# A change to a kernel

A Trainium2 kernel in Tile for eight cores. Each change is traced through the code before it is run; then its result is given, and at the end why.

## The inputs

From the reference program:

~~~python
D_MODEL = 1024
BATCH = 1
SEQ = 512
DEPTH = 1
SSD_D_INNER = 1024
SSD_HEAD_DIM = 64
SSD_HEADS = SSD_D_INNER // SSD_HEAD_DIM
SSD_GROUPS = 2
SSD_STATE = 128
SSD_CONV = 4
SSD_CHUNK = 128
SSD_CONV_DIM = SSD_D_INNER + 2 * SSD_GROUPS * SSD_STATE
ATTN_HEAD_DIM = 128
ATTN_HEADS_PER_GROUP = 4
DILATED_GROUPS = ((128, 1), (512, 4), (2048, 16))
ATTN_HEADS = ATTN_HEADS_PER_GROUP * len(DILATED_GROUPS)
ATTN_WIDTH = ATTN_HEADS * ATTN_HEAD_DIM
ATTN_OUT_WIDTH = ATTN_HEADS_PER_GROUP * ATTN_HEAD_DIM
POOL_WINDOWS = (2, 4, 8, 16)
POOL_WIDTH = 1024
POOL_GROUP_WIDTH = POOL_WIDTH // len(POOL_WINDOWS)
N_BRANCHES = 3
D_FF = 4 * D_MODEL
EPS = 1e-6
IN_SIZES = (SSD_D_INNER, SSD_CONV_DIM, SSD_HEADS, ATTN_WIDTH, ATTN_WIDTH, ATTN_WIDTH, POOL_WIDTH, N_BRANCHES * D_MODEL)
IN_WIDTH = SSD_D_INNER + SSD_CONV_DIM + SSD_HEADS + 3 * ATTN_WIDTH + POOL_WIDTH + N_BRANCHES * D_MODEL
kernel_name = "hybrid_ssd_dilattn_pool_gated"
_drawn_inputs = setup_float32
def setup_float32(seed: int = 0) -> dict:
    key = jax.random.key(0)
    ks = jax.random.split(key, 24)
    n = jax.random.normal
    L, D = DEPTH, D_MODEL
    u01 = jax.random.uniform(ks[9], (L, SSD_HEADS))
    dt0 = jnp.exp(u01 * (math.log(0.1) - math.log(0.001)) + math.log(0.001))
    return {
        "x": n(ks[0], (BATCH, SEQ, D), jnp.float32),
        "c": n(ks[1], (BATCH, D), jnp.float32),
        "w_ada": n(ks[2], (L, D, 6 * D)) * D ** -0.5,
        "b_ada": n(ks[3], (L, 6 * D)) * 0.01,
        "norm1_w": 1.0 + 0.05 * n(ks[4], (L, D)),
        "norm2_w": 1.0 + 0.05 * n(ks[5], (L, D)),
        "w_in": n(ks[6], (L, D, IN_WIDTH)) * D ** -0.5,
        "conv_w": n(ks[7], (L, SSD_CONV, SSD_CONV_DIM)) * SSD_CONV ** -0.5,
        "conv_b": n(ks[8], (L, SSD_CONV_DIM)) * 0.01,
        "dt_bias": dt0 + jnp.log(-jnp.expm1(-dt0)),
        "a_log": jnp.log(jax.random.uniform(ks[10], (L, SSD_HEADS), minval=1.0, maxval=16.0)),
        "d_skip": 1.0 + 0.05 * n(ks[11], (L, SSD_HEADS)),
        "ssd_norm_w": 1.0 + 0.05 * n(ks[12], (L, SSD_D_INNER)),
        "w_ssd_out": n(ks[13], (L, SSD_D_INNER, D)) * SSD_D_INNER ** -0.5,
        "q_norm_w": 1.0 + 0.05 * n(ks[14], (L, ATTN_HEAD_DIM)),
        "k_norm_w": 1.0 + 0.05 * n(ks[15], (L, ATTN_HEAD_DIM)),
        "w_attn_out": n(ks[16], (L, ATTN_OUT_WIDTH, D)) * ATTN_OUT_WIDTH ** -0.5,
        "w_pool_mix": n(ks[17], (L, len(POOL_WINDOWS), POOL_GROUP_WIDTH, POOL_GROUP_WIDTH)) * POOL_GROUP_WIDTH ** -0.5,
        "pool_scale": 1.0 + 0.05 * n(ks[18], (L, POOL_WIDTH)),
        "w_pool_out": n(ks[19], (L, POOL_WIDTH, D)) * POOL_WIDTH ** -0.5,
        "w_out": n(ks[20], (L, D, D)) * D ** -0.5,
        "w_ff1": n(ks[21], (L, D, D_FF)) * D ** -0.5,
        "w_ff2": n(ks[22], (L, D_FF, D)) * D_FF ** -0.5,
    }
def setup_float32(seed=0):
    import zlib
    import numpy as np
    out = dict(_drawn_inputs(seed))
    spreads = {}
    factors = {'b_ada': 3.101,
     'conv_b': 8.0,
     'd_skip': 7.707,
     'ssd_norm_w': 3.972,
     'q_norm_w': 8.0,
     'k_norm_w': 8.0,
     'pool_scale': 3.813}
    for name, (base, spread) in spreads.items():
        noise = np.random.default_rng([zlib.crc32(name.encode()), seed]).standard_normal(out[name].shape)
        drawn = base * np.exp(spread * noise) if base else spread * noise
        out[name] = __import__('jax').numpy.asarray(drawn.astype(out[name].dtype))
    for name, factor in factors.items():
        out[name] = (out[name] * factor).astype(out[name].dtype)
    return out
def setup_inputs():
    return {k: jnp.asarray(v).astype(jnp.bfloat16) for k, v in setup_float32(0).items()}
~~~

## The kernel

This version passes the check below. Parts that the changes do not touch are left out, as marked.

~~~python
import math
import ml_dtypes
import numpy as np
import concourse.bass as bass
from concourse import mybir
BF = mybir.dt.bfloat16
F32 = mybir.dt.float32
A = mybir.AluOpType
AF = mybir.ActivationFunctionType
AX = mybir.AxisListType
RG = [list(range(8))]
EPS = 1e-6
# ... lines 13 to 19 stand in the diff
        return [start ** (i + 1) for i in range(k)]
# ... lines 21 to 45 stand in the diff
    t = np.arange(128)[None, :]
    for r in range(8):
        w = 2 ** (r // 2 + 1)
        inw = (s <= t) & (s > t - w)
        cnt = np.minimum(t + 1, w)
        out[r, :, 0:128] = inw / cnt - (s == t)
        out[r, :, 128:256] = inw / w - (s == t)
        t16 = np.arange(16)[None, :]
        out[r, :, 256:272] = ((s - 128) > t16 - w) / w
    return out.astype(ml_dtypes.bfloat16)
def kernel(tc, ins, outs):
    nc = tc.nc
    PE, DVE, ACT, POOL, SP = nc.tensor, nc.vector, nc.scalar, nc.gpsimd, nc.sync
    def dbg(name, ap):
        if DBG is not None and name in DBG:
            d = nc.dram_tensor(name, list(ap.shape), ap.dtype)
            SP.dma_start(d[:], ap)
    ident_np = np.eye(128, dtype=np.float32)
    sidx = np.arange(128)
    tri_np = (sidx[:, None] <= sidx[None, :]).astype(np.float32)
    cf = nc.inline_tensor(np.ascontiguousarray(np.concatenate([tri_np, ident_np], 1)), name="cf32")
    cb = nc.inline_tensor(np.ascontiguousarray(np.concatenate(
        [ident_np, np.where(tri_np > 0, 0.0, NEG)], 1).astype(ml_dtypes.bfloat16)), name="cbf16")
    sel_np = np.zeros((24, 12, 128), np.float32)
    for j in range(8):
        sel_np[[j, j + 8, j + 16], j] = 1.0
# ... lines 72 to 78 stand in the diff
    hi = pid // 2
    par = pid % 2
    bcs = hi % 2
    def dep(a, b, sync=True):
        cls = mybir.DependencyClass.Sync if sync else mybir.DependencyClass.NoSync
        tc.add_manual_dep(a.ins, b.ins.name, mybir.DependencyInfo(cls, mybir.DependencyReason.DATA), reason="order")
    with tc.sbuf_pool(name="sb", bufs=1) as sb, \
            tc.psum_pool(name="ps", bufs=6) as ps, tc.psum_pool(name="ps2", bufs=1) as ps2, \
            nc.allow_non_contiguous_dma(reason="small"), nc.allow_low_precision(reason="bf16"), \
            tc.manual_schedule(engines={mybir.EngineType.PE, mybir.EngineType.DVE, mybir.EngineType.Activation}):
        def pst(dtype=F32, n=512):
            return ps.tile([128, n], dtype, name="pst", tag="pst")
        c_sb = sb.tile([128, 8], BF, name="c_sb")
# ... lines 92 to 110 stand in the diff
            return w4[:, slot * 1024:(slot + 1) * 1024].rearrange("p (k n) -> p k n", k=8)
        w_dt = sb.tile([128, 8, 2], BF, name="w_dt")
        SP.dma_start(w_dt[:], wv[:, :, bass.ds(pid * 2 + 2560, 2)])
        w_bc = w4s(0)
        SP.dma_start(w_bc, wv[:, :, bass.ds(g * 128 + bcs * 256 + 2048, 128)])
        dtp_sb = sb.tile([128, 2, 2], BF, name="dtp_sb")
        SP.dma_start(dtp_sb[:, 0, :], ins["dt_bias"][0, bass.ds(pid * 2, 2)].partition_broadcast(128))
        SP.dma_start(dtp_sb[:, 1, :], ins["a_log"][0, bass.ds(pid * 2, 2)].partition_broadcast(128))
        cf_sb = sb.tile([128, 256], F32, name="cf_sb")
# ... lines 120 to 133 stand in the diff
        sel = sb.tile([24, 12, 128], BF, name="sel")
        SP.dma_start(sel[:], csel[:].rearrange("p (j m) -> p j m", j=12))
        ACT.preload_act_table_set("natural_log_exp_and_others")
        eps_sb = sb.tile([128, 1], F32, name="eps_sb")
        DVE.memset(eps_sb[:], EPS)
        nhalf = sb.tile([128, 12], F32, name="nhalf")
        DVE.memset(nhalf[:], -0.5)
        phalf = sb.tile([128, 4], F32, name="phalf")
# ... lines 142 to 149 left out
        DVE.memset(bcw[:, :, 0:3], 0.0)
        def gather(out, in_, pat, stream):
            with tc.collective(replica_groups=RG, shared_outs=[out], sems=1, stream=stream) as cc:
                (recv,) = cc.sems
                kw = {"rearrange": pat} if "R p S" in pat.split("->")[0] else {"repeat": pat}
                cc.remote_dma_broadcast_einops(out, in_, remote_sem=recv, **kw)
                cc.wait_inc(recv, 16, acquire=[out])
        GP = "R p f -> S p R f"
# ... lines 158 to 164 stand in the diff
        DVE.tensor_scalar(ce[:], ce[:], 1.0, None, op0=A.add)
        cr = sb.tile([128, 8], F32, name="cr")
# ... lines 167 to 219 stand in the diff
            dep(i_, modA_i if len(lds) < w else lds[len(lds) - w])
            lds.append(i_)
        def wload(name, off, slot=None):
            if slot is None:
                t = sb.tile([128, 8, 128], BF, name=name)[:]
            else:
                t = w4s(slot)
            ld(t, wv[:, :, bass.ds(off, 128)])
            return t
        w_xs = wload("w_xs", pid * 128 + 1024, 1)
        w_qkv = sb.tile([128, 8, 9, 128], BF, name="w_qkv", tag="t_qkv")
# ... lines 231 to 258 stand in the diff
            ld(w_f1[:, kk * 4:kk * 4 + 4], f1v[:, kk * 4:kk * 4 + 4, bass.ds(pid * 512, 512)])
        w_f2 = sb.tile([128, 4, 1024], BF, name="w_f2")
        for jj in range(2):
            ld(w_f2[:, jj * 2:jj * 2 + 2], ins["w_ff2"][0, bass.ds(pid * 512 + jj * 256, 256), :].rearrange("(j p) n -> p j n", p=128))
        hT = sb.tile([128, 8, 512], BF, name="hT", tag="t_hT")
        al1 = sb.tile([128, 8], F32, name="al1")
        mflat = mods[:].rearrange("p r t -> p (r t)")
        DVE.scalar_tensor_tensor(al1[:], mflat[:, 8:16], 1.0, colsA[:, 48:56], op0=A.add, op1=A.mult)
        for k in range(8):
            src = tps[k // 2][:, (k % 2) * 512:(k % 2) * 512 + 512]
            if k not in (2, 4, 6):
                DVE.tensor_scalar(hT[:, k], src, al1[:, k:k + 1], mflat[:, k:k + 1], op0=A.mult, op1=A.add)
# ... lines 271 to 284 stand in the diff
                PE.matmul(dt_ps[:, t * 2:t * 2 + 2], lhsT=hT[:, k, t * 128:(t + 1) * 128], rhs=w_dt[:, k, :],
                          start=k == 0 and t == 0, stop=k == 7, skip_group_check=True)
        cols = sb.tile([128, 17], F32, name="cols")
        DVE.tensor_copy(cols[:, 0:4], colsB[:, bass.ds(pid, 4, step=12)])
        DVE.tensor_copy(cols[:, 12:13], colsB[:, bass.ds(pid + 48, 1)])
        DVE.tensor_copy(cols[:, 13:15], colsB[:, bass.ds(g + 56, 2, step=2)])
        hcb = sb.tile([128, 3], F32, name="hcb")
        DVE.tensor_scalar(hcb[:], cols[:, 12:15], 0.5, None, op0=A.mult)
        cdiag = sb.tile([128, 12, 128], BF, name="cdiag")
        for j in range(4):
            DVE.tensor_scalar(cdiag[:, j], identb, cols[:, j:j + 1], None, op0=A.mult)
        dtr = sb.tile([128, 4, 2], F32, name="dtr")
        DVE.tensor_tensor(dtr[:], dt_ps[:, 0:8].rearrange("p (t h) -> p t h", h=2),
                          dtp_sb[:, 0:1, :].broadcast_to([128, 4, 2]), op=A.add)
        dta = sb.tile([128, 4, 2], F32, name="dta")
        DVE.tensor_scalar(dta[:], dtr[:], 0.0, -1.0, op0=A.max, op1=A.mult)
        DVE.scalar_tensor_tensor(dta[:], dta[:], 2.0, dtr[:], op0=A.mult, op1=A.add)
        ACT.activation(dta[:], dta[:], AF.Exp)
        ACT.activation(dta[:], dta[:], AF.Ln, bias=1.0)
        ACT.preload_act_table_set("exp_and_others")
        dt = sb.tile([128, 4, 2], F32, name="dt")
        DVE.scalar_tensor_tensor(dt[:], dtr[:], 0.0, dta[:], op0=A.max, op1=A.add)
        dtA = sb.tile([128, 2, 4], F32, name="dtA")
        DVE.scalar_tensor_tensor(dtA[:].rearrange("p h t -> p t h"), dt[:], -1.0, nA[:].unsqueeze(1).broadcast_to([128, 4, 2]),
                                 op0=A.mult, op1=A.mult)
        dbg("d_dt", dt[:])
        def projT(w):
            p_ = pst()
            for k in range(8):
                PE.matmul(p_[:], lhsT=w[:, k], rhs=hT[:, k], start=k == 0, stop=k == 7)
            return p_
        def conv(win, j0):
            cp = pst()
            for k in range(4):
                PE.matmul(cp[:], lhsT=cdiag[:, j0 + k], rhs=win[:, k:k + 512], start=k == 0, stop=k == 3)
            return cp
        def silu1(cp, ci):
            th = sb.tile([128, 512], BF, name=f"th{ci}", tag="th", bufs=3)
            ACT.activation(th[:], cp[:], AF.Tanh, scale=0.5, bias=hcb[:, ci:ci + 1])
            return th
        def silu2(cp, th, out, ci):
            DVE.tensor_scalar(th[:], th[:], 0.5, 0.5, op0=A.mult, op1=A.add)
            DVE.scalar_tensor_tensor(out, cp[:], cols[:, 12 + ci:13 + ci], th[:], op0=A.add, op1=A.mult)
        xsT = sb.tile([128, 512], BF, name="xsT")
        BT = sb.tile([128, 512], BF, name="BT")
# ... lines 330 to 336 stand in the diff
        ACT.copy(xw[:, 3:515], p_[:])
        ac_ps = pst()
        PE.matmul(ac_ps[:, 0:8], lhsT=tri, rhs=dtA[:].rearrange("p h t -> p (h t)"), start=True, stop=True)
        cpx = conv(xw, 0)
        acum = sb.tile([128, 8], F32, name="acum")
        DVE.tensor_copy(acum[:], ac_ps[:, 0:8])
        ac3 = sb.tile([128, 24], BF, name="ac3")
        acr = sb.tile([128, 8], F32, name="acr")
        DVE.tensor_copy(ac3[:, 0:8], acum[:])
        DVE.tensor_tensor(acr[:], acum[:], ac3[:, 0:8], op=A.subtract)
        DVE.tensor_copy(ac3[:, 8:16], acr[:])
        DVE.tensor_tensor(ac3[:, 16:24], acr[:], ac3[:, 8:16], op=A.subtract)
# ... lines 349 to 355 stand in the diff
        dbg("d_xsT", xsT[:])
        payk = sb.tile([128, 512], BF, name="payk")
        qT = sb.tile([128, 2, 3, 128], BF, name="qT")
        kT = sb.tile([128, 2, 2, 128], BF, name="kT")
        v_sb = sb.tile([128, 2, 2, 128], BF, name="v_sb")
        def proj3(j, r2):
            pj = pst()
            for k in range(8):
                PE.matmul(pj[:, 0:384], lhsT=hT[:, k, bass.ds(par + 2 * r2, 128, step=4)],
# ... lines 365 to 371 left out
        def qk_sq(j, r2):
            ACT.activation(sqt[j][:, r2 * 3:r2 * 3 + 3].rearrange("p a b -> p (a b)"), pq[j, r2][:, 0:384], AF.Square)
        def qk_red(j, r2):
            DVE.tensor_reduce(s6[j][:, r2 * 3:r2 * 3 + 3], sqt[j][:, r2 * 3:r2 * 3 + 3], axis=AX.X, op=A.add)
        def qk_pow(j):
            DVE.tensor_scalar(s6[j][:], s6[j][:], 1.0 / 128, EPS, op0=A.mult, op1=A.add)
            POOL.tensor_tensor(r6[j][:], s6[j][:], nhalf[:, 0:6], op=A.pow)
        def qk_nrm(j):
            for r2 in range(2):
                DVE.tensor_tensor(qkn[j][:, r2 * 3:r2 * 3 + 3], pq[j, r2][:, 0:384].rearrange("p (a b) -> p a b", a=3),
                                  r6[j][:, r2 * 3:r2 * 3 + 3].unsqueeze(2).broadcast_to([128, 3, 128]), op=A.mult)
        def qk_tr(j):
            tp = pst(BF, 1024)
            for m in range(6):
                PE.transpose(tp[:, m * 128:(m + 1) * 128], qkn[j][:, m], identb)
            return tp
        PE.transpose(act_ps[0:24, 0:128], ac3[:], identb)
# ... lines 389 to 398 left out
        for m in range(2):
            for q in range(2):
                DVE.tensor_copy(
                    bcw[:, m, 3:515].rearrange("p (a r q) -> p q r a", r=2, q=2)[:, q],
                    evb[:, bass.ds(g * 4 + (2 * m + q), 1), :].squeeze(1).rearrange("p (r a) -> p r a", r=2))
        ACT.activation(eac[:].rearrange("p h t l -> p (h t l)"), ab_ps[:].rearrange("p h t l -> p (h t l)"), AF.Exp)
# ... lines 405 to 418 left out
        ACT.activation(wd[:], wd[:], AF.Exp)
        ACT.activation(cd[:], cd[:], AF.Exp)
        for h in range(2):
            PE.matmul(ab_ps[:, h], lhsT=acT[:, 1], rhs=sel[:, h * 4:h * 4 + 4], start=False, stop=False, skip_group_check=True)
            PE.matmul(ab_ps[:, h], lhsT=identb, rhs=maskneg.unsqueeze(1).broadcast_to([128, 4, 128]), start=False, stop=True,
# ... lines 424 to 427 left out
        dbg("d_BT", BT[:])
        dbg("d_CT", CT[:])
        ACT.activation(dec[:].rearrange("p h t l -> p (h t l)"), ab_ps[:].rearrange("p h t l -> p (h t l)"), AF.Exp)
# ... lines 431 to 434 left out
        DVE.tensor_scalar(qT[:].rearrange("p r m a -> p (r m a)"), tpq[:, 0:768], wqk[:], None, op0=A.mult)
        qk_red(1, 0)
        tx = pst(BF, 1024)
        for t in range(4):
            PE.transpose(tx[:, t * 128:(t + 1) * 128], xsT[:, t * 128:(t + 1) * 128], identb)
        for t in range(3):
            PE.transpose(tx[:, 512 + t * 128:512 + (t + 1) * 128], BT[:, t * 128:(t + 1) * 128], identb)
# ... lines 442 to 447 left out
        ACT.copy(Brow[:].rearrange("p a b -> p (a b)"), tx[:, 512:896])
        cbt = sb.tile([128, 512], BF, name="cbt", tag="th", bufs=3)
        ACT.copy(cbt[:], cbt_ps[:])
# ... lines 451 to 464 left out
        ACT.copy(payk[:, 256:384], pv0[:, 0:128])
        ACT.copy(payk[:, 0:256].rearrange("p (r a) -> p r a", r=2), t3[:, :, 0])
        gather(evkv[:, 0], payk[:, 0:256], GP, "k")
        ACT.copy(v_sb[:, 0].rearrange("p a b -> p (a b)"), pv0[:, 128:384])
        ACT.copy(kT[:], t3[:, :, 1:3])
        ACT.copy(payk[:, 384:512], pv1[:, 0:128])
        gather(evkv[:, 1], payk[:, 256:512], GP, "v")
        ACT.copy(v_sb[:, 1].rearrange("p a b -> p (a b)"), pv1[:, 128:384])
# ... lines 473 to 483 left out
        ACT.copy(H[:, 0], st_ps[:, 0:128])
        for t in (1, 2):
            for h in range(2):
                DVE.scalar_tensor_tensor(H[:, t, h * 64:(h + 1) * 64], H[:, t - 1, h * 64:(h + 1) * 64], cd[:, h * 4 + t:h * 4 + t + 1],
                                         st_ps[:, t * 128 + h * 64:t * 128 + (h + 1) * 64], op0=A.mult, op1=A.add)
        ACT.copy(Hb[:], H[:])
# ... lines 490 to 492 left out
        ACT.activation(thz[:], pz[:], AF.Tanh, scale=0.5)
        DVE.scalar_tensor_tensor(zs[:], thz[:], 1.0, pz[:], op0=A.add, op1=A.mult)
# ... lines 495 to 505 left out
        DVE.scalar_tensor_tensor(yf[:], xsT[:], dskf[:], y_ps[:], op0=A.mult, op1=A.add)
        DVE.tensor_tensor(yb[:], yf[:], zs[:], op=A.mult)
        dbg("d_yb", yb[:])
        ysq = sb.tile([128, 512], BF, name="ysq", tag="th", bufs=3)
        ACT.activation(ysq[:], yb[:], AF.Square)
        oT = sb.tile([128, 256], BF, name="oT")
        mx = [sb.tile([128, 1], F32, name=f"mx{r2}") for r2 in range(2)]
        nmx = [sb.tile([128, 1], F32, name=f"nmx{r2}") for r2 in range(2)]
        sm = [sb.tile([128, 1], F32, name=f"sm{r2}") for r2 in range(2)]
        rv = [sb.tile([128, 1], F32, name=f"rv{r2}") for r2 in range(2)]
        scs = [sb.tile([128, 768], F32, name=f"sc{r2}", tag="sqsc", bufs=2) for r2 in range(2)]
        prs = [sb.tile([128, 768], BF, name=f"pr{r2}", tag="qp", bufs=2) for r2 in range(2)]
        pTs = [sb.tile([128, 6, 128], BF, name=f"pT{r2}", tag="pT", bufs=2) for r2 in range(2)]
        def att_scores(r2):
            sc_ps = ps2.tile([128, 1024], F32, name="sc_ps", tag="big")
            for gi in range(2):
                PE.matmul(sc_ps[:, 512 + gi * 128:512 + (gi + 1) * 128], lhsT=qT[:, r2, 1 + gi], rhs=kT[:, r2, gi], start=True, stop=True)
            for q in range(2):
                PE.matmul(sc_ps[:, q * 256:(q + 1) * 256], lhsT=qT[:, r2, 0], rhs=evkv[:, 0, bass.ds(hi * 2 + q, 1), :].squeeze(1),
                          start=True, stop=True)
            DVE.tensor_tensor_reduce(scs[r2][:], sc_ps[:, 0:768], abias[:, r2], 1.0, NEG, A.add, A.max, mx[r2][:])
            DVE.tensor_scalar(nmx[r2][:], mx[r2][:], -1.0, None, op0=A.mult)
            ACT.activation(prs[r2][:], scs[r2][:], AF.Exp, bias=nmx[r2][:], accum_out=sm[r2][:])
        def att_nrm(r2):
            DVE.reciprocal(rv[r2][:], sm[r2][:])
            DVE.tensor_scalar(prs[r2][:], prs[r2][:], rv[r2][:], None, op0=A.mult)
        def att_tr(r2):
            tp = pst(BF, 1024)
            for b in range(6):
                PE.transpose(tp[:, b * 128:(b + 1) * 128], prs[r2][:, b * 128:(b + 1) * 128], identb)
            ACT.copy(pTs[r2][:].rearrange("p a b -> p (a b)"), tp[:, 0:768])
        def att_pv(r2):
            o_ps = pst()
            for b in range(6):
                if b < 4:
                    vv = evkv[:, 1, bass.ds(hi * 2 + b // 2, 1), (b % 2) * 128:(b % 2) * 128 + 128].squeeze(1)
                else:
                    vv = v_sb[:, r2, b - 4]
                PE.matmul(o_ps[:, 0:128], lhsT=vv, rhs=pTs[r2][:, b], start=b == 0, stop=b == 5)
            DVE.tensor_copy(oT[:, r2 * 128:(r2 + 1) * 128], o_ps[:, 0:128])
        gt = {}
        for m in range(3):
            gt[m] = sb.tile([128, 512], BF, name=f"gate{m}")
        def gate(m, hs):
            sl = slice(hs * 256, hs * 256 + 256)
            p_ = pst()
            for k in range(8):
                PE.matmul(p_[:, 0:256], lhsT=w_g[m][:, k], rhs=hT[:, k, sl], start=k == 0, stop=k == 7)
            ACT.activation(gt[m][:, sl], p_[:, 0:256], AF.Tanh, scale=0.5)
# ... lines 555 to 560 stand in the diff
            for k in range(8):
                PE.matmul(u_ps[:, t * 128:(t + 1) * 128], lhsT=hT[:, k, t * 128:(t + 1) * 128], rhs=w_u[:, k],
                          start=k == 0, stop=k == 7)
        u_sb = sb.tile([128, 4, 128], BF, name="u_sb")
        ACT.copy(u_sb[:].rearrange("p a b -> p (a b)"), u_ps[:])
        ss_ps = pst()
        for t in range(4):
            PE.matmul(ss_ps[:, t:t + 1], lhsT=ysq[:, t * 128:(t + 1) * 128], rhs=onesb[:], start=True, stop=True)
# ... lines 569 to 571 left out
        gather(ssg[:], ssy[:], GP, "s")
# ... lines 573 to 580 left out
        ACT.copy(plT[:], pl_ps[:])
        dbg("d_plT", plT[:])
        pg = sb.tile([128, 8, 512], BF, name="pg", tag="t_x")
        gather(pg[:], plT[:], GP, "p")
# ... lines 585 to 588 left out
        DVE.tensor_reduce(sst[:], ssg[:, bass.ds(g * 4, 4), :].rearrange("p r t -> p t r"), axis=AX.X, op=A.add)
        DVE.tensor_scalar(sst[:], sst[:], 1.0 / 512, 4.0 * EPS, op0=A.mult, op1=A.add)
        rsy = sb.tile([128, 4], F32, name="rsy")
        POOL.tensor_tensor(rsy[:], sst[:], nhalf[:, 0:4], op=A.pow)
# ... lines 593 to 602 left out
        PE.transpose(rt_ps[0:8, 0:128], rh[:], identb)
# ... lines 604 to 607 left out
        gather(og[:], oT[:], GP, "o")
        dbg("d_oT", oT[:])
        rb_ps = pst()
        for t in range(4):
            PE.matmul(rb_ps[:, t * 128:(t + 1) * 128], lhsT=sel[0:8, 8 + t], rhs=rt[:], start=True, stop=True)
        yn = sb.tile([128, 512], BF, name="yn")
        DVE.scalar_tensor_tensor(yn[:], yb[:], cols[:, 16:17], rb_ps[:], op0=A.mult, op1=A.mult)
        dbg("d_yn", yn[:])
        yg = sb.tile([128, 8, 512], BF, name="yg")
        gather(yg[:], yn[:], GP, "y")
# ... lines 618 to 641 stand in the diff
                    ACT.activation(mixT[:, gg * 2 + oh], tp[:, oh * 256:(oh + 1) * 256], AF.Copy, scale=sc_)
        wpf = sb.tile([128, 8, 128], BF, name="wpf")
        for half in range(2):
            wp_ps = pst()
            for gi in range(4):
                gih = half * 4 + gi
# ... lines 648 to 662 stand in the diff
            pP = pst()
            for k in range(8):
                PE.matmul(pP[:, 0:256], lhsT=wpf[:, k], rhs=pg[:, k, sl], start=k == 0, stop=k == 7)
            DVE.tensor_tensor(m1[hs][:], pP[:, 0:256], gt[2][:, sl], op=A.mult)
        def attn_out(hs):
            sl = slice(hs * 256, hs * 256 + 256)
            pA = pst()
# ... lines 670 to 675 left out
            DVE.tensor_tensor(m2[:].rearrange("c (a r p) -> c a r p", r=2, p=2),
                              pA[:, 0:256].rearrange("c (p r a) -> c a r p", p=2, r=2),
                              gt[1][:, sl].rearrange("c (a r p) -> c a r p", r=2, p=2), op=A.mult)
            DVE.tensor_tensor(m1[hs][:], m1[hs][:], m2[:], op=A.add)
        def ssd_out(hs):
            sl = slice(hs * 256, hs * 256 + 256)
            pS = pst()
            for k in range(8):
                PE.matmul(pS[:, 0:256], lhsT=w_so[:, k], rhs=yg[:, k, sl], start=k == 0, stop=k == 7)
# ... lines 685 to 692 stand in the diff
        for m in (2, 1, 0):
            gate(m, 1)
        for m in (2, 1, 0):
            gate_fin(m, 1)
# ... lines 697 to 714 stand in the diff
        zp = [sb.tile([128, 256], BF, name=f"zp{hs}") for hs in range(2)]
        x1q = [sb.tile([128, 256], BF, name=f"x1q{hs}") for hs in range(2)]
        def wout(hs):
            sl = slice(hs * 256, hs * 256 + 256)
            pO = pst()
            for k in range(8):
                PE.matmul(pO[:, 0:256], lhsT=w_o[:, k], rhs=mgg[:, hs, k, 0:256], start=k == 0, stop=k == 7)
            DVE.scalar_tensor_tensor(x1[:, sl], pO[:, 0:256], g1c, xoT[:, sl], op0=A.mult, op1=A.add)
            DVE.tensor_scalar(zp[hs][:], x1[:, sl], a2c[:], None, op0=A.mult)
            gather(zgt[:, hs], zp[hs][:], GP, f"z{hs}")
            ACT.activation(x1q[hs][:], x1[:, sl], AF.Square)
        def zsend(hs):
# ... lines 727 to 730 left out
            gather(sqg[hs][:], sqp[hs][:], GP, f"q{hs}")
        wout(0)
        b_ps = pst()
        for j in range(4):
            for k in range(8):
                PE.matmul(b_ps[:, j:j + 1], lhsT=w_f1[:, k, j * 128:(j + 1) * 128], rhs=sh2b[:, k:k + 1], start=k == 0, stop=k == 7)
# ... lines 737 to 741 left out
        def x1rows():
            xr_ps = pst()
            for t in range(4):
                PE.transpose(xr_ps[:, t * 128:(t + 1) * 128], x1[:, t * 128:(t + 1) * 128], identf)
            ACT.copy(x1r, xr_ps[:])
        ff = sb.tile([128, 2, 4, 256], BF, name="ff", tag="t_mix")
# ... lines 748 to 760 left out
        def sigma1(hs):
            s2 = sb.tile([128, 2], F32, name=f"s2{hs}")
            DVE.tensor_reduce(s2[:], sqg[hs][:].rearrange("p r t -> p t r"), axis=AX.X, op=A.add)
            DVE.tensor_scalar(s2[:], s2[:], 1.0 / 1024, EPS, op0=A.mult, op1=A.add)
            sig = sb.tile([128, 2], F32, name=f"sig{hs}")
            POOL.tensor_tensor(sig[:], s2[:], phalf[:, 0:2], op=A.pow)
# ... lines 767 to 774 left out
        def sigma2(hs):
            st2_ps = pst(BF, 1024)
            PE.transpose(st2_ps[0:8, 0:128], sgbs[hs][:], identb)
# ... lines 778 to 780 left out
        def sigma3(hs, sT):
# ... lines 782 to 785 left out
            ACT.copy(sgb[:], sb_ps[:, 0:256])
            sgbs[hs] = sgb
        def act(hs, j):
            v = sb.tile([128, 256], F32, name=f"v{hs}{j}", tag="m1", bufs=2)
            DVE.scalar_tensor_tensor(v[:], sgbs[hs][:], bcol[:, j:j + 1], pf[hs, j][:, 0:256], op0=A.mult, op1=A.add)
            rl = sb.tile([128, 256], BF, name=f"rl{hs}{j}", tag="rl", bufs=3)
            ACT.activation(rl[:], v[:], AF.Relu)
            ACT.activation(ff[:, hs, j], rl[:], AF.Square)
        def ff2(t):
            hs, t2 = t // 2, t % 2
            for hf in range(2):
# ... lines 797 to 804 left out
                else:
                    ACT.copy(dst, src)
            gather(prx[:, t], pt[:, t], "R p S f -> S p R f", f"a{t}")
        def last(t):
            pR = pst()
            for k in range(8):
                PE.matmul(pR[:, 0:128], lhsT=identb, rhs=prx[:, t, k], start=k == 0, stop=k == 7)
            fo = sb.tile([128, 128], F32, name=f"fo{t}", tag="fo", bufs=2)
            DVE.scalar_tensor_tensor(fo[:], pR[:, 0:128], r2s[t // 2][:, t % 2:t % 2 + 1], g2b[:], op0=A.mult, op1=A.mult)
            DVE.tensor_tensor(xo[:, t], fo[:], x1r[:, t * 128:(t + 1) * 128], op=A.add)
            gather(fin[:, t], xo[:, t], "R p c -> S p R c", f"f{t}")
            (SP if t % 2 else ACT).dma_start(outs[0][0, t * 128:(t + 1) * 128, :], fin[:, t].rearrange("p r c -> p (r c)"))
# ... lines 817 to 847 left out
~~~

## The check

Each version is built for the chip and then run in the instruction-level simulator with its race detector on. The run must end, and the outputs must be finite and agree with the reference within bounds. A version can fail by a data race, a semaphore race, a deadlock, NaN or inf, wrong values, a read of memory that it has not written, or a refusal by the build. The simulator fills memory that was never written with NaN and refuses most reads of bytes that still belong to an earlier tile. Tile gives a tile its slot at its first write; tiles of one tag take their slots in the order in which the code first writes them, while other ready work may be reordered; a deadlock over slots is found when the kernel is built.

## Change 1, to the kernel above

~~~diff
--- before.py
+++ after.py
@@ -13,7 +13,7 @@
 NEG = -1e30
 DBG = None
 def input_shard_spec():
-    return {}
+    return {"w_pool_out": (None, None, ("core_a", "core_b", "hbm"))}
 def _slopes(n):
     def pow2(k):
         start = 2.0 ** (-8.0 / k)
@@ -21,25 +21,22 @@
     c = 2 ** math.floor(math.log2(n))
     s = pow2(n) if c == n else pow2(c) + pow2(2 * c)[0::2][: n - c]
     return np.sort(np.asarray(s, np.float32))[::-1].copy()
-def _attn_bias():
-    sl = _slopes(12).reshape(3, 4)
-    out = np.full((8, 128, 2, 768), NEG, np.float32)
+def _attn_dist():
+    out = np.full((8, 128, 1280), NEG, np.float32)
     a = np.arange(128)[:, None]
     b = np.arange(128)[None, :]
     for r in range(8):
-        i, p = r // 2, r % 2
+        p = r % 2
         for r2 in range(2):
             for q in range(2):
                 for rho in range(2):
                     d = (4 * a + 2 * r2 + p) - (4 * b + 2 * rho + q)
-                    ok = (d >= 0) & (d <= 128)
-                    c0 = (q * 2 + rho) * 128
-                    out[r, :, r2, c0:c0 + 128] = np.where(ok, -sl[0, i] * d.astype(np.float32), NEG)
-            d = 4 * (a - b)
-            out[r, :, r2, 512:640] = np.where(d >= 0, -sl[1, i] * d.astype(np.float32), NEG)
-            ok = (d >= 0) & ((a - b) % 4 == 0)
-            out[r, :, r2, 640:768] = np.where(ok, -sl[2, i] * d.astype(np.float32), NEG)
-    return out.reshape(8, 128, 1536)
+                    c0 = r2 * 512 + (q * 2 + rho) * 128
+                    out[r, :, c0:c0 + 128] = np.where((d >= 0) & (d <= 128), -d, NEG)
+        d = 4 * (a - b)
+        out[r, :, 1024:1152] = np.where(d >= 0, -d, NEG)
+        out[r, :, 1152:1280] = np.where((d >= 0) & ((a - b) % 4 == 0), -d, NEG)
+    return out.astype(ml_dtypes.bfloat16)
 def _pool_band():
     out = np.zeros((8, 128, 272), np.float32)
     s = np.arange(128)[:, None]
@@ -72,7 +69,8 @@
     for j in range(4):
         sel_np[[j, j + 4], 8 + j] = 1.0
     csel = nc.inline_tensor(np.ascontiguousarray(sel_np.reshape(24, -1).astype(ml_dtypes.bfloat16)), name="csel")
-    cbias = nc.inline_tensor(_attn_bias(), name="cbias")
+    cdist = nc.inline_tensor(_attn_dist(), name="cdist")
+    cslope = nc.inline_tensor(np.ascontiguousarray(_slopes(12).reshape(3, 4).T[np.arange(8) // 2]), name="cslope")
     cband = nc.inline_tensor(_pool_band(), name="cband")
     pid = nc.partition_id()
     g = pid // 4
@@ -92,19 +90,19 @@
         SP.dma_start(c_sb[:], ins["c"][0].rearrange("(p k) -> p k", p=128))
         rowsA = sb.tile([56, 128], BF, name="rowsA")
         cb_sb = sb.tile([128, 256], BF, name="cb_sb")
-        SP.dma_start(cb_sb[:], cb[:])
+        ACT.dma_start(cb_sb[:], cb[:])
         identb = cb_sb[:, 0:128]
         maskneg = cb_sb[:, 128:256]
         x_sb = sb.tile([128, 4, 1024], BF, name="x_sb", tag="t_x")
         xv = ins["x"][0].rearrange("(t p) d -> p t d", p=128)
-        ACT.dma_start(x_sb[:, 0], xv[:, 0])
-        SP.dma_start(x_sb[:, 1], xv[:, 1])
+        SP.dma_start(x_sb[:, 0], xv[:, 0])
+        ACT.dma_start(x_sb[:, 1], xv[:, 1])
         ACT.dma_start(x_sb[:, 2], xv[:, 2])
-        SP.dma_start(x_sb[:, 3], xv[:, 3])
-        SP.dma_start(rowsA[0:48, :], ins["b_ada"][0].rearrange("(a b) -> a b", b=128))
-        SP.dma_start(rowsA[48:56, :], ins["norm1_w"][0].rearrange("(a b) -> a b", b=128))
         w_adaA = sb.tile([128, 8, 256], BF, name="w_adaA", tag="t_adaA")
         SP.dma_start(w_adaA[:], ins["w_ada"][0].rearrange("(p k) n -> p k n", p=128)[:, :, bass.ds(pid * 256, 256)])
+        SP.dma_start(x_sb[:, 3], xv[:, 3])
+        POOL.dma_start(rowsA[0:48, :], ins["b_ada"][0].rearrange("(a b) -> a b", b=128))
+        POOL.dma_start(rowsA[48:56, :], ins["norm1_w"][0].rearrange("(a b) -> a b", b=128))
         wv = ins["w_in"][0].rearrange("(k p) n -> p k n", p=128)
         w4 = sb.tile([128, 4 * 1024 + 64], BF, name="w4", tag="t_w4")
         def w4s(slot):
@@ -120,14 +118,15 @@
         SP.dma_start(cf_sb[:], cf[:])
         tri = cf_sb[:, 0:128]
         identf = cf_sb[:, 128:256]
-        rowsB = sb.tile([86, 128], BF, name="rowsB")
+        rowsB = sb.tile([78, 128], BF, name="rowsB")
         POOL.dma_start(rowsB[0:48, :], ins["conv_w"][0].rearrange("k (a b) -> (k a) b", b=128))
         POOL.dma_start(rowsB[48:60, :], ins["conv_b"][0].rearrange("(a b) -> a b", b=128))
-        POOL.dma_start(rowsB[60:68, :], ins["pool_scale"][0].rearrange("(a b) -> a b", b=128))
-        POOL.dma_start(rowsB[68:76, :], ins["norm2_w"][0].rearrange("(a b) -> a b", b=128))
-        POOL.dma_start(rowsB[76:84, :], ins["ssd_norm_w"][0].rearrange("(a b) -> a b", b=128))
-        POOL.dma_start(rowsB[84:85, :], ins["q_norm_w"][:, :])
-        POOL.dma_start(rowsB[85:86, :], ins["k_norm_w"][:, :])
+        POOL.dma_start(rowsB[60:68, :], ins["norm2_w"][0].rearrange("(a b) -> a b", b=128))
+        POOL.dma_start(rowsB[68:76, :], ins["ssd_norm_w"][0].rearrange("(a b) -> a b", b=128))
+        POOL.dma_start(rowsB[76:77, :], ins["q_norm_w"][:, :])
+        POOL.dma_start(rowsB[77:78, :], ins["k_norm_w"][:, :])
+        rowsP = sb.tile([4, 256], BF, name="rowsP")
+        POOL.dma_start(rowsP[:], ins["pool_scale"][0].rearrange("(a b) -> a b", b=256))
         dsk = sb.tile([128, 1], BF, name="dsk")
         for h in range(2):
             POOL.dma_start(dsk[h * 64:(h + 1) * 64, :], ins["d_skip"][0, bass.ds(pid * 2 + h, 1)].partition_broadcast(64))
@@ -158,7 +157,7 @@
         wz = sb.tile([128, 512], BF, name="wz", tag="th", bufs=3)
         DVE.memset(wz[:], 0.0)
         wu_ps = pst()
-        for _ in range(14):
+        for _ in range(17):
             PE.matmul(wu_ps[:], lhsT=wz[:, 0:128], rhs=wz[:], start=True, stop=True)
         ce = sb.tile([128, 8], F32, name="ce")
         ACT.activation(ce[:], c_sb[:], AF.Exp, scale=-1.0)
@@ -167,53 +166,54 @@
         DVE.reciprocal(cr[:], ce[:])
         cond = sb.tile([128, 8], BF, name="cond")
         DVE.tensor_tensor(cond[:], c_sb[:], cr[:], op=A.mult)
-        ss = sb.tile([128, 4], F32, name="ss")
+        ss = sb.tile([128, 5], F32, name="ss")
         rs1 = sb.tile([128, 4], F32, name="rs1")
         xn = sb.tile([128, 4, 1024], BF, name="xn", tag="t_xn")
         colsA_ps = pst(BF, 1024)
-        PE.transpose(colsA_ps[:, 0:56], rowsA[:], identb[0:56, 0:56])
         tps = [pst(BF, 1024) for _ in range(4)]
         jts = [sb.tile([128, 1024], BF, name=f"junk{t}", tag="junk", bufs=2) for t in range(2)]
-        scol = {0: 0, 2: 1, 1: 2, 3: 3}
-        for t in (0, 2):
-            ACT.activation(jts[0][:], x_sb[:, t], AF.Square, accum_out=ss[:, scol[t]:scol[t] + 1])
-        for t in (1, 3):
-            DVE.scalar_tensor_tensor(jts[1][:], x_sb[:, t], 1.0, x_sb[:, t], op0=A.mult, op1=A.mult,
-                                     accum_out=ss[:, scol[t]:scol[t] + 1])
-        for c2 in (0, 2):
-            ACT.activation(rs1[:, c2:c2 + 2], ss[:, c2:c2 + 2], AF.Ln, scale=1.0 / 1024, bias=eps_sb[:])
-            ACT.activation(rs1[:, c2:c2 + 2], rs1[:, c2:c2 + 2], AF.Exp, scale=-0.5)
+        def rstd(c0, c1):
+            ACT.activation(rs1[:, c0:c1], ss[:, c0:c1], AF.Ln, scale=1.0 / 1024, bias=eps_sb[:])
+            ACT.activation(rs1[:, c0:c1], rs1[:, c0:c1], AF.Exp, scale=-0.5)
+        DVE.scalar_tensor_tensor(jts[1][:], x_sb[:, 1], 1.0, x_sb[:, 1], op0=A.mult, op1=A.mult, accum_out=ss[:, 1:2])
+        ACT.activation(jts[0][:], x_sb[:, 0], AF.Square, accum_out=ss[:, 0:1])
+        rstd(0, 2)
+        ACT.activation(jts[0][:], x_sb[:, 2], AF.Square, accum_out=ss[:, 2:3])
+        rstd(2, 3)
+        ACT.activation(jts[0][:, 0:512], x_sb[:, 3, 0:512], AF.Square, accum_out=ss[:, 3:4])
+        colsA = sb.tile([128, 56], F32, name="colsA")
+        mod_ps = pst()
+        modA = sb.tile([128, 2], F32, name="modA")
+        def xnorm(t, c0=0, c1=1024):
+            DVE.tensor_scalar(xn[:, t, c0:c1], x_sb[:, t, c0:c1], rs1[:, t:t + 1], None, op0=A.mult)
+        def xtr(t, ks):
+            for k in ks:
+                PE.transpose(tps[k // 2][:, (k % 2) * 512 + t * 128:(k % 2) * 512 + (t + 1) * 128],
+                             xn[:, t, k * 128:(k + 1) * 128], identb)
+        xnorm(0)
+        xtr(0, range(8))
+        PE.transpose(colsA_ps[:, 0:56], rowsA[:], identb[0:56, 0:56])
+        DVE.tensor_copy(colsA[:], colsA_ps[:, 0:56])
+        xnorm(1)
+        xtr(1, range(8))
+        for t in range(2):
+            for k in range(8):
+                PE.matmul(mod_ps[:, t:t + 1], lhsT=w_adaA[:, k, t * 128:(t + 1) * 128], rhs=cond[:, k:k + 1],
+                          start=k == 0, stop=k == 7)
+        modA_i = DVE.tensor_tensor(modA[:], mod_ps[:, 0:2], colsA[:, bass.ds(pid * 2, 2)], op=A.add)
+        mods = sb.tile([128, 8, 2], F32, name="mods")
+        gather(mods[:], modA[:], GP, "m")
+        xnorm(2)
+        xtr(2, range(8))
+        DVE.scalar_tensor_tensor(jts[1][:, 0:512], x_sb[:, 3, 512:1024], 1.0, x_sb[:, 3, 512:1024], op0=A.mult, op1=A.mult,
+                                 accum_out=ss[:, 4:5])
+        DVE.tensor_tensor(ss[:, 3:4], ss[:, 3:4], ss[:, 4:5], op=A.add)
+        rstd(3, 4)
+        xnorm(3, 0, 512)
+        xnorm(3, 512, 1024)
+        xtr(3, range(8))
         nA = sb.tile([128, 2], F32, name="nA")
         ACT.activation(nA[:], dtp_sb[:, 1, :], AF.Exp)
-        colsA = sb.tile([128, 56], F32, name="colsA")
-        DVE.tensor_copy(colsA[:], colsA_ps[:, 0:56])
-        mod_ps = pst()
-        for t in range(2):
-            for k in range(8):
-                PE.matmul(mod_ps[:, t:t + 1], lhsT=w_adaA[:, k, t * 128:(t + 1) * 128], rhs=cond[:, k:k + 1],
-                          start=k == 0, stop=k == 7)
-        def xnorm(t):
-            DVE.tensor_scalar(xn[:, t], x_sb[:, t], rs1[:, scol[t]:scol[t] + 1], None, op0=A.mult)
-        def xtr(t, k):
-            PE.transpose(tps[k // 2][:, (k % 2) * 512 + t * 128:(k % 2) * 512 + (t + 1) * 128],
-                         xn[:, t, k * 128:(k + 1) * 128], identb)
-        for t in (0, 2):
-            xnorm(t)
-            for k in range(8):
-                xtr(t, k)
-        modA = sb.tile([128, 2], F32, name="modA")
-        modA_i = DVE.tensor_tensor(modA[:], mod_ps[:, 0:2], colsA[:, bass.ds(pid * 2, 2)], op=A.add)
-        xnorm(1)
-        xnorm(3)
-        for k in range(8):
-            xtr(1, k)
-            xtr(3, k)
-        cols_ps = pst(BF, 1024)
-        PE.transpose(cols_ps[:, 0:86], rowsB[:], identb[0:86, 0:86])
-        colsB = sb.tile([128, 86], F32, name="colsB")
-        ACT.copy(colsB[:], cols_ps[:, 0:86])
-        mods = sb.tile([128, 8, 2], F32, name="mods")
-        gather(mods[:], modA[:], GP, "m")
         lds = []
         def ld(t, src, w=3):
             i_ = SP.dma_start(t, src)
@@ -231,28 +231,27 @@
         for j in range(9):
             ld(w_qkv[:, :, j, :], wv[:, :, bass.ds(hi * 128 + (2576 + 512 * j), 128)])
         w_z = wload("w_z", pid * 128, 2)
-        abias = sb.tile([128, 2, 768], F32, name="abias", tag="t_ab")
-        ld(abias[:], cbias[bass.ds(pid, 1)].squeeze(0).rearrange("p (a b) -> p a b", a=2))
+        dist = sb.tile([128, 1280], BF, name="dist", tag="t_mix")
+        slope = sb.tile([128, 3], F32, name="slope")
+        ld(dist[:], cdist[bass.ds(pid, 1)].squeeze(0))
+        ld(slope[:], cslope[bass.ds(pid, 1), :].partition_broadcast(128) if False else cslope[bass.ds(pid, 1), :].squeeze(0).partition_broadcast(128))
         w_u = wload("w_u", pid * 128 + 7184, 3)
         band = sb.tile([128, 272], BF, name="band")
         ld(band[:], cband[bass.ds(pid, 1)].squeeze(0))
         w_g = [wload(f"w_g{m}", pid * 128 + (8208 + 1024 * m)) for m in range(3)]
-        w_adaB = sb.tile([128, 8, 4, 128], BF, name="w_adaB", tag="t_adaB")
-        adv = ins["w_ada"][0].rearrange("(p k) (m n) -> p k m n", p=128, m=6)
-        for m in range(4):
-            ld(w_adaB[:, :, m, :], adv[:, :, 2 + m, bass.ds(pid * 128, 128)])
+        w_adaB = sb.tile([128, 8, 512], BF, name="w_adaB", tag="t_adaB")
+        ld(w_adaB[:], ins["w_ada"][0].rearrange("(p k) n -> p k n", p=128)[:, :, bass.ds(pid * 512 + 2048, 512)])
         w_mix = sb.tile([128, 8, 256], BF, name="w_mix", tag="t_mix")
         ld(w_mix[:], ins["w_pool_mix"][0].rearrange("g (ih p) o -> p (g ih) o", p=128))
         def oload(name, key, nk):
             t = sb.tile([128, nk, 128], BF, name=name)
             ld(t[:], ins[key][0].rearrange("(k p) n -> p k n", p=128)[:, :, bass.ds(pid * 128, 128)])
             return t
-        w_po = oload("w_po", "w_pool_out", 8)
+        w_po = sb.tile([128, 4, 2, 128], BF, name="w_po")
+        ld(w_po[:], ins["w_pool_out"][0].rearrange("(g p o) n -> p g o n", p=128, o=2))
         w_so = oload("w_so", "w_ssd_out", 8)
         w_ao = oload("w_ao", "w_attn_out", 4)
         w_o = oload("w_o", "w_out", 8)
-        x_own = sb.tile([128, 4, 128], BF, name="x_own")
-        ld(x_own[:], xv[:, :, bass.ds(pid * 128, 128)])
         w_f1 = sb.tile([128, 8, 512], BF, name="w_f1")
         f1v = ins["w_ff1"][0].rearrange("(k p) n -> p k n", p=128)
         for kk in range(2):
@@ -271,14 +270,31 @@
             else:
                 ACT.activation(hT[:, k], src, AF.Identity, scale=al1[:, k:k + 1], bias=mflat[:, k:k + 1])
         dbg("d_hT", hT[:])
+        cols_ps = pst(BF, 1024)
+        PE.transpose(cols_ps[:, 0:78], rowsB[:], identb[0:78, 0:78])
+        for o in range(2):
+            PE.transpose(cols_ps[:, 80 + 4 * o:84 + 4 * o], rowsP[:, o:256:2], identb[0:4, 0:4])
+        xoT = sb.tile([128, 512], BF, name="xoT")
+        xo_ps = pst(BF, 1024)
+        for t in range(4):
+            PE.transpose(xo_ps[:, t * 128:(t + 1) * 128], x_sb[:, t, bass.ds(pid * 128, 128)], identb)
         payb = sb.tile([128, 256], BF, name="payb")
         bc_ps = pst()
         for k in range(8):
             PE.matmul(bc_ps[:, 0:256], lhsT=w_bc[:, k],
                       rhs=hT[:, k, bass.ds(par, 256, step=2)].rearrange("p (a r) -> p r a", r=2), start=k == 0, stop=k == 7)
         ACT.copy(payb[:], bc_ps[:, 0:256])
+        colsB = sb.tile([128, 88], F32, name="colsB")
+        ACT.copy(colsB[:], cols_ps[:, 0:88])
+        ACT.copy(xoT[:], xo_ps[:, 0:512])
         evb = sb.tile([128, 8, 256], BF, name="evb")
         gather(evb[:], payb[:], GP, "b")
+        abias = sb.tile([128, 2, 768], F32, name="abias", tag="t_ab")
+        for r2 in range(2):
+            POOL.tensor_scalar(abias[:, r2, 0:512], dist[:, r2 * 512:r2 * 512 + 512], slope[:, 0:1], None, op0=A.mult)
+            for m in (1, 2):
+                POOL.tensor_scalar(abias[:, r2, 384 + m * 128:512 + m * 128], dist[:, 896 + m * 128:1024 + m * 128], slope[:, m:m + 1], None,
+                                   op0=A.mult)
         dt_ps = pst()
         for k in range(8):
             for t in range(4):
@@ -330,7 +346,7 @@
         CT = sb.tile([128, 512], BF, name="CT")
         DVE.tensor_copy(cols[:, 4:8], colsB[:, bass.ds(g + 8, 4, step=12)])
         DVE.tensor_copy(cols[:, 8:12], colsB[:, bass.ds(g + 10, 4, step=12)])
-        DVE.tensor_copy(cols[:, 15:17], colsB[:, bass.ds(pid + 68, 2, step=8)])
+        DVE.tensor_copy(cols[:, 15:17], colsB[:, bass.ds(pid + 60, 2, step=8)])
         for j in range(4, 12):
             DVE.tensor_scalar(cdiag[:, j], identb, cols[:, j:j + 1], None, op0=A.mult)
         p_ = projT(w_xs)
@@ -349,7 +365,7 @@
         act_ps = pst(BF, 1024)
         thx = silu1(cpx, 0)
         wqk = sb.tile([128, 1], F32, name="wqk")
-        DVE.scalar_tensor_tensor(wqk[:], colsB[:, 84:85], 128 ** -0.5, colsB[:, 85:86], op0=A.mult, op1=A.mult)
+        DVE.scalar_tensor_tensor(wqk[:], colsB[:, 76:77], 128 ** -0.5, colsB[:, 77:78], op0=A.mult, op1=A.mult)
         dskf = sb.tile([128, 1], F32, name="dskf")
         DVE.tensor_copy(dskf[:], dsk[:])
         silu2(cpx, thx, xsT[:], 0)
@@ -555,6 +571,14 @@
         def gate_fin(m, hs):
             sl = slice(hs * 256, hs * 256 + 256)
             DVE.tensor_scalar(gt[m][:, sl], gt[m][:, sl], 0.5, 0.5, op0=A.mult, op1=A.add)
+        modB_ps = pst()
+        for m in range(4):
+            for k in range(8):
+                PE.matmul(modB_ps[:, m:m + 1], lhsT=w_adaB[:, k, m * 128:(m + 1) * 128], rhs=cond[:, k:k + 1], start=k == 0, stop=k == 7)
+        modB = sb.tile([128, 4], F32, name="modB")
+        DVE.tensor_tensor(modB[:], modB_ps[:, 0:4], colsA[:, bass.ds(pid * 4 + 16, 4)], op=A.add)
+        modg = sb.tile([128, 8, 4], F32, name="modg")
+        gather(modg[:], modB[:], GP, "n")
         att_scores(0)
         u_ps = pst()
         for t in range(4):
@@ -618,24 +642,23 @@
         gate_fin(0, 0)
         gate(1, 0)
         gate_fin(1, 0)
-        modB_ps = pst()
-        for m in range(4):
-            for k in range(8):
-                PE.matmul(modB_ps[:, m:m + 1], lhsT=w_adaB[:, k, m], rhs=cond[:, k:k + 1], start=k == 0, stop=k == 7)
-        modB = sb.tile([128, 4], F32, name="modB")
-        DVE.tensor_tensor(modB[:], modB_ps[:, 0:4], colsA[:, bass.ds(pid + 16, 4, step=8)], op=A.add)
-        g1c, sh2c, sc2c, g2c = (modB[:, m:m + 1] for m in range(4))
+        mgf = modg[:].rearrange("p r b -> p (r b)")
+        own = sb.tile([128, 4], F32, name="own")
+        DVE.tensor_copy(own[:], mgf[:, bass.ds(pid, 4, step=8)])
+        g1c, sh2c, sc2c, g2c = (own[:, m:m + 1] for m in range(4))
         a2c = sb.tile([128, 1], F32, name="a2c")
         DVE.scalar_tensor_tensor(a2c[:], sc2c, 1.0, cols[:, 15:16], op0=A.add, op1=A.mult)
+        sh2b = sb.tile([128, 8], BF, name="sh2b")
+        DVE.tensor_copy(sh2b[:], mgf[:, 8:16])
         mixT = sb.tile([128, 8, 256], BF, name="mixT", tag="t_adaA")
         for gg in range(4):
             tp = pst(BF, 1024)
             for oh in range(2):
                 for ih in range(2):
                     PE.transpose(tp[:, oh * 256 + ih * 128:oh * 256 + (ih + 1) * 128],
-                                 w_mix[:, gg * 2 + ih, oh * 128:(oh + 1) * 128], identb)
+                                 w_mix[:, gg * 2 + ih, oh:256:2], identb)
             for oh in range(2):
-                sc_ = colsB[:, 60 + gg * 2 + oh:61 + gg * 2 + oh]
+                sc_ = colsB[:, 80 + oh * 4 + gg:81 + oh * 4 + gg]
                 if oh == 0:
                     DVE.tensor_scalar(mixT[:, gg * 2 + oh], tp[:, oh * 256:(oh + 1) * 256], sc_, None, op0=A.mult)
                 else:
@@ -648,15 +671,12 @@
                 gg, ih = gih // 2, gih % 2
                 for oh in range(2):
                     PE.matmul(wp_ps[:, gi * 128:(gi + 1) * 128], lhsT=mixT[:, gg * 2 + oh, ih * 128:(ih + 1) * 128],
-                              rhs=w_po[:, gg * 2 + oh], start=oh == 0, stop=oh == 1)
+                              rhs=w_po[:, gg, oh], start=oh == 0, stop=oh == 1)
             ACT.copy(wpf[:, half * 4:half * 4 + 4].rearrange("p a b -> p (a b)"), wp_ps[:])
-        xb = sb.tile([128, 3, 512], F32, name="xb", tag="t_ab")
-        xoT, x1, x1r = xb[:, 0], xb[:, 1], xb[:, 2]
-        mg = sb.tile([128, 2, 258], BF, name="mg")
-        DVE.tensor_copy(mg[:, 0, 256:257], sh2c)
-        DVE.memset(mg[:, 0, 257:258], 0.0)
-        DVE.memset(mg[:, 1, 256:258], 0.0)
-        mgg = sb.tile([128, 2, 8, 258], BF, name="mgg")
+        xb = sb.tile([128, 2, 512], F32, name="xb", tag="t_ab")
+        x1, x1r = xb[:, 0], xb[:, 1]
+        mg = sb.tile([128, 2, 256], BF, name="mg")
+        mgg = sb.tile([128, 2, 8, 256], BF, name="mgg")
         m1 = [sb.tile([128, 256], F32, name=f"m1{hs}", tag="m1", bufs=2) for hs in range(2)]
         def pool_out(hs):
             sl = slice(hs * 256, hs * 256 + 256)
@@ -685,8 +705,7 @@
             m3 = sb.tile([128, 256], F32, name=f"m3{hs}", tag="m2", bufs=2)
             DVE.tensor_tensor(m3[:], pS[:, 0:256], gt[0][:, sl], op=A.mult)
             DVE.tensor_tensor(mg[:, hs, 0:256], m1[hs][:], m3[:], op=A.add)
-            n_ = 258 if hs == 0 else 256
-            gather(mgg[:, hs, :, 0:n_], mg[:, hs, 0:n_], GP, f"g{hs}")
+            gather(mgg[:, hs], mg[:, hs], GP, f"g{hs}")
         pool_out(0)
         attn_out(0)
         ssd_out(0)
@@ -697,18 +716,12 @@
         pool_out(1)
         attn_out(1)
         ssd_out(1)
-        xo_ps = pst(BF, 1024)
-        for t in range(4):
-            PE.transpose(xo_ps[:, t * 128:(t + 1) * 128], x_own[:, t], identb)
-        ACT.copy(xoT, xo_ps[:, 0:512])
         g2l = sb.tile([128, 128], F32, name="g2l")
         DVE.tensor_scalar(g2l[:], onesf[:], g2c, None, op0=A.mult)
         g2_ps = pst()
         PE.matmul(g2_ps[:, 0:128], lhsT=g2l[:], rhs=identf, start=True, stop=True)
         g2b = sb.tile([128, 128], F32, name="g2b")
         DVE.tensor_copy(g2b[:], g2_ps[:, 0:128])
-        sh2b = sb.tile([128, 8], BF, name="sh2b")
-        DVE.tensor_copy(sh2b[:], mgg[:, 0, :, 256])
         zgt = sb.tile([128, 2, 8, 256], BF, name="zgt", tag="t_w4")
         sqg = [sb.tile([128, 8, 2], F32, name=f"sqg{hs}") for hs in range(2)]
         sqp = [sb.tile([128, 2], F32, name=f"sqp{hs}") for hs in range(2)]
~~~

### Trace

1. Hunks in diff order.
- `input_shard_spec` shards the last axis of `w_pool_out`.
- `_attn_bias` becomes bf16 `_attn_dist` [8,128,1280], plus `cslope` [8,3].
- DMA queues of `cb_sb`, `x_sb`, `rowsA` are permuted.
- `rowsB` shrinks from 86 to 78 rows; `rowsP` [4,256] is new.
- 17 warm-up matmuls instead of 14.
- RMS statistics, transposes and the `mods` gather are reordered; the `cols_ps` block leaves this place.
- `dist` joins tag `t_mix`; `slope` is new; `w_adaB` becomes 512 contiguous columns; `w_po` becomes [128,4,2,128]; `x_own` goes.
- After `hT`: `cols_ps`, `xoT`, `xo_ps`, `colsB` [128,88], and `abias` computed on POOL.
- Indices 68 to 60, 84/85 to 76/77.
- `modB` moves up, with a gather `modg`; `own` and `sh2b` come from it.
- `mixT` uses stride 2; `xb` has two rows; `mg`/`mgg` lose two columns.

2. Bias values. Is bf16 exact for the distances? Group 0 keeps 0..128, and the others are multiples of 4 up to 508, that is 4 times at most 127; both fit in eight significant bits. `_slopes(12).reshape(3, 4).T[np.arange(8) // 2]` gives row r = slopes of head r//2. For m=1 the POOL op writes `abias` 512:640 from `dist` 1024:1152; for m=2 it writes 640:768 from 1152:1280. For r2=1 the first op reads 512:1024. All 768 columns of both halves are written, from SBUF to SBUF, legal for POOL.

3. Tag `t_mix`: `dist` (2560 B), `w_mix` (4096 B), `ff` (4096 B), one slot. Does the `w_mix` load close a cycle? It waits for the six POOL reads of `dist`. Those need `dist`, `slope` and the `t_ab` slot, whose first tile is `abias`. The two loads stand before `w_mix` in the `ld` chain, and `w_adaB`, which `modB` needs, stands before it as well. The wait only delays `w_po` and later loads, none of which the POOL operations read. No cycle appears in the printed lines.

4. Statistics. `ss` has five columns: tile 1 by DVE into 1, tile 0 by ACT into 0, `rstd(0, 2)`; tile 2 into 2, `rstd(2, 3)`; tile 3 in halves into 3 and 4, summed into 3 before `rstd(3, 4)`. `rs1[:, t:t + 1]` therefore matches t for each `xnorm`. `xn[:, 3]` is filled in two halves before `xtr(3, range(8))`. The values hold.

5. PSUM slots, tag `pst`, six. First writes: `wu_ps`, four `tps`, `colsA_ps`, making six; then `mod_ps` needs one. `wu_ps` has no later reader, so a slot is available without waiting on `hT`. Afterwards `cols_ps`, `xo_ps` and `bc_ps` take slots freed by `colsA_ps`, `mod_ps` and `tps`. The `hT` instructions that free `tps` precede all of these consumers on ACT and DVE. No slot deadlock.

6. `rowsB` layout: 48 conv_w, 12 conv_b, norm2 at 60:68, ssd_norm at 68:76, q at 76, k at 77. `bass.ds(pid + 60, 2, step=8)` gives 60+pid and 68+pid; at pid=7, 67 and 75. `wqk` uses 76 and 77. All 78 rows are loaded.

7. Now the columns of `cols_ps`. Writers: `PE.transpose(cols_ps[:, 0:78], rowsB[:], ...)` covers 0..77. The loop `cols_ps[:, 80 + 4 * o:84 + 4 * o]` covers 80..83 at o=0 and 84..87 at o=1. The reader is `ACT.copy(colsB[:], cols_ps[:, 0:88])`, which covers 0..87. Who writes columns 78 and 79? The PSUM page says a 2-byte transpose writes words of two slots; 78 is an even count, so the last pair is columns 76 and 77 and no padding reaches 78. The run at 80 starts at byte 160, a word boundary, and goes upward. Columns 78 and 79, bytes 156 to 159 of every partition, have no writer in this tile.

8. Could older content make that read harmless? If the slot held `colsA_ps`, that tile wrote only columns 0:56, bytes 0 to 111, so bytes 156 to 159 are still the never-written filling. If it held `wu_ps` or a `tps`, those bytes were written whole by that tile and belong to it. `mod_ps` wrote only bytes 0 to 7. In each case the copy reads bytes that `cols_ps` never wrote. The old copy was `cols_ps[:, 0:86]` behind an 86-column transpose, without a gap; the gap is created by placing pool_scale at 80. `colsB[:, 78:80]` is used by no printed line, so no output depends on it, but the read itself is executed on every core and every schedule.

9. pool_scale and mix. Column 80+4·o+g, partition p, holds scale g·256+2p+o; `81 + oh * 4 + gg` ends the matching slice. `w_mix[..., oh:256:2]` takes output 2p+oh, and `"(g p o) n -> p g o n"` puts row g·256+2p+o at [p,g,o]. Consistent. With the sharding, `w_po` takes 128 columns; the Trainium skill does not say how the axis names order against `pid`, so that order stays unproved.

10. `modB`. Core r covers ada columns 2048+512r, rows 16+4r: `bass.ds(pid * 4 + 16, 4)`. Flat `mgf` index 4r+m is the block after 16, so g1 is 0..7, sh2 8..15, sc2 16..23, g2 24..31. `own` takes pid+8m, and `sh2b` takes 8:16. Both follow `gather(modg[:], ...)`.

11. `xoT` is read from `x_sb` before `pg` takes tag `t_x`; the transposes write all of `xo_ps[:, 0:512]`. `mgg` is read only at 0:256. `x1` and `x1r` are rows 0 and 1 of the two-row `xb`. SBUF growth is small and partly offset by `x_own`.

12. Weighing. The shard order is unknown but not shown faulty. The certain fault is the ACT copy of `cols_ps[:, 0:88]` over unwritten columns 78 and 79, met early, just after `hT`. The forecast is a refused read of unwritten or foreign PSUM bytes, with NaN on the way as the lesser alternative if the slot is the one `colsA_ps` used.

Verdict before the run: it reads memory that it has not written, or goes out of bounds (chance of passing: 14 in 100).

### Result

The version read memory that it had not written, or went out of bounds.

~~~text
concourse.bass_interp.WorkerFailure: Worker process crashed during simulation: 1 (exit code 1), 3 (exit code 1), 4 (exit code 1), 6 (exit code 1), 8 (exit code 1)
Worker 1 raised RuntimeError: Attempt to read data for psum tensor pst_334 (id: 8) accessed memory that's partially uninitialized
(The other workers' errors are in this exception's `raised`, and on stderr.)
~~~

## Trying a fix

Step 7 found it: the message's partially uninitialized PSUM read fits `cols_ps[:, 0:88]`, whose columns 78 and 79 nothing writes; `pst_334` is likely that `pst` tile. Copying only written ranges keeps every `colsB` index; no other printed copy shows such a gap.

~~~diff
--- before.py
+++ after.py
@@ -286,5 +286,6 @@
         ACT.copy(payb[:], bc_ps[:, 0:256])
         colsB = sb.tile([128, 88], F32, name="colsB")
-        ACT.copy(colsB[:], cols_ps[:, 0:88])
+        ACT.copy(colsB[:, 0:78], cols_ps[:, 0:78])
+        ACT.copy(colsB[:, 80:88], cols_ps[:, 80:88])
         ACT.copy(xoT[:], xo_ps[:, 0:512])
         evb = sb.tile([128, 8, 256], BF, name="evb")
~~~

The two copies read columns 0 to 77 and 80 to 87, all written by the three transposes. No printed reader takes `colsB` columns 78 or 79, and no tile grows. One more ACT instruction brings no new dependency. The run stopped early, so a later fault may have been hidden: the order of the sharded axis against `pid`, the `modg` gather, or a value mismatch. The indices traced so far agree, so passing is likelier. Chance of passing: 80 in 100.

The patched version passed the check.

The run confirms that, with both copies confined to written columns, the version passes in the simulator; the patched version was not run on a chip. It cures the fault: the read of columns 78 and 79 is gone, not hidden. It gives up no part of the change and adds one ACT instruction. Closing the gap in the `cols_ps` layout and shifting the `sc_` indices is another place to mend.

## Why change 1 failed

The deciding rule comes from the check's statement: memory that the version has not written may not be read by a copy such as this `ACT.copy`, whether or not the value is used later. Before the change one 86-column transpose stood before the copy of `cols_ps[:, 0:86]`, so the range read was the range written.

On a chip (not run) the copy would put stale bits in `colsB[:, 78:80]`, which no printed line reads. Only the checker objects, as far as the printed lines show.

The trace in hindsight. The forecast was right. Step 7 decided it by listing the writers against the reader; step 8 then asked what an earlier tile could have left there. The `colsA_ps` case of step 8 assumes that this tile did not take the slot that `wu_ps` had left. If it did, `wu_ps` had already written bytes 156 to 159 there. Which slot `cols_ps` received is not printed. Step 9 left the shard axis order unproved. The patched version keeps the sharding and passes, which settles that order for the simulator, not for the chip. Step 12 named no second certain fault, and the run showed none.

To carry over. When a change alters which instructions fill a tile, as where several transposes into column ranges replace one, list the ranges written and compare them with the range that each reader takes; a gap between two ranges is read too.
